# Reordering scores, weight transposes and q/k transposes within each layer-0 step of the PE schedule

A Trainium2 kernel in Tile, reviewed for correctness before it was run.

## The reference

~~~python
import math
import jax, jax.numpy as jnp
from jax import lax
import numpy as np
D_MODEL = 1024
BATCH = 1
SEQ = 1024
DEPTH = 2
HEAD_DIM = 64
N_A_LAYERS = DEPTH // 2
N_B_LAYERS = DEPTH - N_A_LAYERS
MAIN_W = (3 * D_MODEL) // 4
DIFF_HEADS = MAIN_W // (2 * HEAD_DIM)
DIFF_W = DIFF_HEADS * 2 * HEAD_DIM
SB_HEADS = MAIN_W // HEAD_DIM
SB_W = SB_HEADS * HEAD_DIM
MEM_HEADS = 4
MEM_LEN = 256
MEM_W = D_MODEL - MAIN_W
MEM_HEAD_DIM = MEM_W // MEM_HEADS
MIX_W = DIFF_W + MEM_W
A_IN = 3 * DIFF_W + MEM_W + MIX_W
B_IN = SB_W + MEM_W + MIX_W
ROPE_DIM = HEAD_DIM // 4
ROPE_THETA = 500000.0
BLOCK = 128
EPS = 1e-6
kernel_name = "yoco_diffattn_stickbreak_memory_hybrid"
def rms_norm(x, g):
    xf = x.astype(jnp.float32)
    y = xf * lax.rsqrt(jnp.mean(xf * xf, axis=-1, keepdims=True) + EPS)
    return (y * g.astype(jnp.float32)).astype(x.dtype)
def rope_cos_sin(positions):
    inv = ROPE_THETA ** (-jnp.arange(0, ROPE_DIM, 2, dtype=jnp.float32) / ROPE_DIM)
    ang = positions.astype(jnp.float32)[..., None] * inv
    return jnp.cos(ang), jnp.sin(ang)
def apply_partial_rope(x, cos, sin):
    half = ROPE_DIM // 2
    c = cos[:, :, None, None, :].astype(x.dtype)
    s = sin[:, :, None, None, :].astype(x.dtype)
    x1 = x[..., :half]
    x2 = x[..., half:ROPE_DIM]
    return jnp.concatenate([x1 * c - x2 * s, x2 * c + x1 * s, x[..., ROPE_DIM:]], axis=-1)
def diff_attention(q, k, v, lam):
    S = q.shape[3]
    scale = HEAD_DIM ** -0.5
    outs = []
    for i in range(S // BLOCK):
        s0, s1 = i * BLOCK, (i + 1) * BLOCK
        sc = jnp.einsum('bchqd,bchkd->bchqk', q[:, :, :, s0:s1], k[:, :, :, :s1]).astype(jnp.float32) * scale
        mask = (s0 + jnp.arange(BLOCK))[:, None] >= jnp.arange(s1)[None, :]
        p = jax.nn.softmax(jnp.where(mask, sc, -jnp.inf), axis=-1)
        w = p[:, 0] - lam * p[:, 1]
        outs.append(jnp.einsum('bhqk,bhkd->bhqd', w.astype(v.dtype), v[:, :, :s1]))
    return jnp.concatenate(outs, axis=2)
def stick_breaking_attention(q, k, v):
    S = q.shape[2]
    scale = HEAD_DIM ** -0.5
    outs = []
    for i in range(S // BLOCK):
        s0, s1 = i * BLOCK, (i + 1) * BLOCK
        z = jnp.einsum('bhqd,bhkd->bhqk', q[:, :, s0:s1], k[:, :, :s1]).astype(jnp.float32) * scale
        mask = (s0 + jnp.arange(BLOCK))[:, None] > jnp.arange(s1)[None, :]
        log_beta = jax.nn.log_sigmoid(z)
        log_1m = jnp.where(mask, jax.nn.log_sigmoid(-z), 0.0)
        suffix = lax.cumsum(log_1m, axis=3, reverse=True) - log_1m
        a = jnp.exp(jnp.where(mask, log_beta + suffix, -jnp.inf))
        outs.append(jnp.einsum('bhqk,bhkd->bhqd', a.astype(v.dtype), v[:, :, :s1]))
    return jnp.concatenate(outs, axis=2)
def memory_attention(qm, mem, l, mem_norm, mem_w_kv, mem_q_norm, mem_k_norm):
    B, S, _ = qm.shape
    M = mem.shape[1]
    kvm = rms_norm(mem, mem_norm[l]) @ mem_w_kv[l]
    km, vm = jnp.split(kvm, 2, axis=-1)
    km = rms_norm(km.reshape(B, M, MEM_HEADS, MEM_HEAD_DIM), mem_k_norm[l])
    vm = vm.reshape(B, M, MEM_HEADS, MEM_HEAD_DIM)
    qh = rms_norm(qm.reshape(B, S, MEM_HEADS, MEM_HEAD_DIM), mem_q_norm[l])
    sc = jnp.einsum('bshd,bmhd->bhsm', qh, km).astype(jnp.float32) * (MEM_HEAD_DIM ** -0.5)
    p = jax.nn.softmax(sc, axis=-1)
    o = jnp.einsum('bhsm,bmhd->bshd', p.astype(vm.dtype), vm)
    return o.reshape(B, S, MEM_W)
def setup_inputs(seed: int = 0) -> dict:
    key = jax.random.key(seed)
    ks = jax.random.split(key, 24)
    nrm = lambda k, shape: jax.random.normal(k, shape, jnp.float32)
    gain = lambda k, shape: 1.0 + 0.02 * nrm(k, shape)
    s_in = D_MODEL ** -0.5
    return {
        "x": nrm(ks[0], (BATCH, SEQ, D_MODEL)),
        "mem": nrm(ks[1], (BATCH, MEM_LEN, D_MODEL)),
        "positions": jnp.broadcast_to(jnp.arange(SEQ, dtype=jnp.int32), (BATCH, SEQ)),
        "a_norm": gain(ks[2], (N_A_LAYERS, D_MODEL)),
        "a_w_in": nrm(ks[3], (N_A_LAYERS, D_MODEL, A_IN)) * s_in,
        "a_q_norm": gain(ks[4], (N_A_LAYERS, HEAD_DIM)),
        "a_k_norm": gain(ks[5], (N_A_LAYERS, HEAD_DIM)),
        "a_lambda_q1": 0.1 * nrm(ks[6], (N_A_LAYERS, HEAD_DIM)),
        "a_lambda_k1": 0.1 * nrm(ks[7], (N_A_LAYERS, HEAD_DIM)),
        "a_lambda_q2": 0.1 * nrm(ks[8], (N_A_LAYERS, HEAD_DIM)),
        "a_lambda_k2": 0.1 * nrm(ks[9], (N_A_LAYERS, HEAD_DIM)),
        "a_subln": gain(ks[10], (N_A_LAYERS, 2 * HEAD_DIM)),
        "a_w_out": nrm(ks[11], (N_A_LAYERS, MIX_W, D_MODEL)) * (MIX_W ** -0.5),
        "kv_norm": gain(ks[12], (D_MODEL,)),
        "w_kv_shared": nrm(ks[13], (D_MODEL, 2 * SB_W)) * s_in,
        "b_norm": gain(ks[14], (N_B_LAYERS, D_MODEL)),
        "b_w_in": nrm(ks[15], (N_B_LAYERS, D_MODEL, B_IN)) * s_in,
        "b_w_out": nrm(ks[16], (N_B_LAYERS, MIX_W, D_MODEL)) * (MIX_W ** -0.5),
        "mem_norm": gain(ks[17], (DEPTH, D_MODEL)),
        "mem_w_kv": nrm(ks[18], (DEPTH, D_MODEL, 2 * MEM_W)) * s_in,
        "mem_q_norm": gain(ks[19], (DEPTH, MEM_HEAD_DIM)),
        "mem_k_norm": gain(ks[20], (DEPTH, MEM_HEAD_DIM)),
    }
def reference(x, mem, positions, a_norm, a_w_in, a_q_norm, a_k_norm, a_lambda_q1, a_lambda_k1,
              a_lambda_q2, a_lambda_k2, a_subln, a_w_out, kv_norm, w_kv_shared, b_norm, b_w_in,
              b_w_out, mem_norm, mem_w_kv, mem_q_norm, mem_k_norm):
    B, S, D = x.shape
    cos, sin = rope_cos_sin(positions)
    k_sb = v_sb = None
    for i in range(DEPTH):
        if i < N_A_LAYERS:
            l = i
            h = rms_norm(x, a_norm[l])
            proj = h @ a_w_in[l]
            q, k, v, qm, gate = jnp.split(
                proj, [DIFF_W, 2 * DIFF_W, 3 * DIFF_W, 3 * DIFF_W + MEM_W], axis=-1)
            q = apply_partial_rope(rms_norm(q.reshape(B, S, 2, DIFF_HEADS, HEAD_DIM), a_q_norm[l]), cos, sin)
            k = apply_partial_rope(rms_norm(k.reshape(B, S, 2, DIFF_HEADS, HEAD_DIM), a_k_norm[l]), cos, sin)
            q = q.transpose(0, 2, 3, 1, 4)
            k = k.transpose(0, 2, 3, 1, 4)
            v = v.reshape(B, S, DIFF_HEADS, 2 * HEAD_DIM).transpose(0, 2, 1, 3)
            lambda_init = 0.8 - 0.6 * math.exp(-0.3 * i)
            lam = (jnp.exp(jnp.sum(a_lambda_q1[l] * a_lambda_k1[l]).astype(jnp.float32))
                   - jnp.exp(jnp.sum(a_lambda_q2[l] * a_lambda_k2[l]).astype(jnp.float32))
                   + lambda_init)
            o = diff_attention(q, k, v, lam).transpose(0, 2, 1, 3)
            o = (rms_norm(o, a_subln[l]) * (1.0 - lambda_init)).reshape(B, S, DIFF_W)
            om = memory_attention(qm, mem, i, mem_norm, mem_w_kv, mem_q_norm, mem_k_norm)
            y = jnp.concatenate([o, om], axis=-1) * jax.nn.silu(gate)
            x = x + y @ a_w_out[l]
        else:
            j = i - N_A_LAYERS
            if i == N_A_LAYERS:
                kv = rms_norm(x, kv_norm) @ w_kv_shared
                k_s, v_s = jnp.split(kv, 2, axis=-1)
                k_sb = k_s.reshape(B, S, SB_HEADS, HEAD_DIM).transpose(0, 2, 1, 3)
                v_sb = v_s.reshape(B, S, SB_HEADS, HEAD_DIM).transpose(0, 2, 1, 3)
            h = rms_norm(x, b_norm[j])
            proj = h @ b_w_in[j]
            q, qm, gate = jnp.split(proj, [SB_W, SB_W + MEM_W], axis=-1)
            q = q.reshape(B, S, SB_HEADS, HEAD_DIM).transpose(0, 2, 1, 3)
            o = stick_breaking_attention(q, k_sb, v_sb).transpose(0, 2, 1, 3).reshape(B, S, SB_W)
            om = memory_attention(qm, mem, i, mem_norm, mem_w_kv, mem_q_norm, mem_k_norm)
            y = jnp.concatenate([o, om], axis=-1) * jax.nn.silu(gate)
            x = x + y @ b_w_out[j]
    return x
_drawn_inputs = setup_inputs
def setup_inputs(seed=0):
    import zlib
    import numpy as np
    out = dict(_drawn_inputs(seed))
    spreads = {}
    factors = {'a_norm': 3.328,
     'a_q_norm': 7.348,
     'a_k_norm': 6.316,
     'a_lambda_q1': 5.236,
     'a_lambda_k2': 8.0,
     'a_subln': 6.139,
     'kv_norm': 8.0,
     'b_norm': 8.0,
     'mem_norm': 8.0,
     'mem_q_norm': 8.0,
     'mem_k_norm': 8.0}
    for name, (base, spread) in spreads.items():
        noise = np.random.default_rng([zlib.crc32(name.encode()), seed]).standard_normal(out[name].shape)
        drawn = base * np.exp(spread * noise) if base else spread * noise
        out[name] = __import__('jax').numpy.asarray(drawn.astype(out[name].dtype))
    for name, factor in factors.items():
        out[name] = (out[name] * factor).astype(out[name].dtype)
    return out
~~~

## The kernel before

This version passed the check below.

Parts that the change does not touch are left out, as marked.

~~~python
from contextlib import ExitStack
import concourse.bass as bass
import concourse.tile as tile
from concourse import mybir
from concourse._compat import with_exitstack
from concourse.masks import make_identity
F32 = mybir.dt.float32
F32R = mybir.dt.float32r
BF16 = mybir.dt.bfloat16
AF = mybir.ActivationFunctionType
ALU = mybir.AluOpType
AX = mybir.AxisListType
PSUM = bass.MemoryType.PSUM
EPS = 1e-6
LAMBDA_INIT = 0.2
NEG = -1e30
HP = 150
NH = 6
TWO_PI = 6.283185307179586476925286766559
GA, GKV, GB, GM, GS = 0, 8, 16, 24, 40
def _parts(value, bits, n):
    import math
# ... lines 23 to 32 left out
def trunk(ctx: ExitStack, tc: tile.TileContext, xT, memT, pos, gains, vecs, wA, wAm, wAg, wAo,
          wB, wBm, wBg, wBo, wM, invf, out):
    nc = tc.nc
    P = 128
    V, S, G, T = nc.vector, nc.scalar, nc.gpsimd, nc.tensor
    cst = ctx.enter_context(tc.tile_pool(name="cst", bufs=1))
    hp = ctx.enter_context(tc.tile_pool(name="hp", bufs=2))
    wp = ctx.enter_context(tc.tile_pool(name="wp", bufs=11))
    rawp = ctx.enter_context(tc.tile_pool(name="rawp", bufs=4))
    kp = ctx.enter_context(tc.tile_pool(name="kp", bufs=3))
    vp = ctx.enter_context(tc.tile_pool(name="vp", bufs=3))
    qp = ctx.enter_context(tc.tile_pool(name="qp", bufs=4))
    ep = ctx.enter_context(tc.tile_pool(name="ep", bufs=4))
    wtp = ctx.enter_context(tc.tile_pool(name="wtp", bufs=2))
    wk = ctx.enter_context(tc.tile_pool(name="wk", bufs=2))
    sm = ctx.enter_context(tc.tile_pool(name="sm", bufs=4))
    slp = ctx.enter_context(tc.tile_pool(name="slp", bufs=5))
    drp = ctx.enter_context(tc.tile_pool(name="drp", bufs=1, space=bass.MemoryType.DRAM))
    psc = ctx.enter_context(tc.tile_pool(name="psc", bufs=3, space=PSUM))
    ppj = ctx.enter_context(tc.tile_pool(name="ppj", bufs=2, space=PSUM))
    ptr = ctx.enter_context(tc.tile_pool(name="ptr", bufs=3, space=PSUM))
    y_dr = [drp.tile([2, 8, P, 512], F32, name=f"y_dr{l}") for l in range(2)]
    kv_dr = drp.tile([P, 2, 512], F32, name="kv_dr")
    x1_dr = drp.tile([2, P, 8, 512], F32, name="x1_dr")
    ident0 = ep.tile([P, P], F32, name="ident0", tag="e")
    make_identity(nc, ident0)
    identR = cst.tile([P, P], F32R, name="identR")
    V.tensor_copy(identR, ident0)
    identF = identR.bitcast(F32)
    maskA = cst.tile([P, 512], BF16, name="maskA")
# ... lines 63 to 65 left out
    onesD = cst.tile([P, 1], F32, name="onesD")
    V.memset(onesD, 1.0 / 1024.0)
    onesV = cst.tile([P, 1], F32, name="onesV")
    V.memset(onesV, 1.0 / 128.0)
    mhalf = cst.tile([P, 8], F32, name="mhalf")
    V.memset(mhalf, -0.5)
    warm = cst.tile([P, 1], F32, name="warm")
    S.activation(warm, mhalf[:, :1], AF.Sin)
    gn = cst.tile([P, 41], F32, name="gn")
    nc.scalar.dma_start(gn, gains)
    vb = cst.tile([P, 6, 64], F32, name="vb")
    pos_i = cst.tile([P, 8], mybir.dt.int32, name="pos_i")
# ... lines 78 to 84 left out
    def load_w(src, n, gcols=(), way="pool", raw=None):
        if raw is None:
            raw = rawp.tile([P, 384], F32, name="raw", tag="raw")
            nc.sync.dma_start(raw[:, :n], src)
        w = wp.tile([P, 2, 384], F32R, name="w", tag="w")
# ... lines 90 to 103 left out
    def load_packed(src, gbase=None, way="pool"):
        ws = []
        flat = src.rearrange("p k m -> p (k m)")
        for i, k0 in enumerate((0, 3, 6)):
            n = min(3, 8 - k0)
            gc = ()
            if gbase is not None:
                gc = [(j * P, (j + 1) * P, gn[:, gbase + k0 + j:gbase + k0 + j + 1]) for j in range(n)]
            ws.append(load_w(flat[:, k0 * P:(k0 + n) * P], n * P, gc, way))
        return lambda part, kt: ws[kt // 3][:, part, (kt % 3) * P:(kt % 3 + 1) * P]
    r_t = [cst.tile([P, 8], F32, name=f"r_t{l}") for l in range(2)]
    er_t = [cst.tile([P, 8], F32, name=f"er_t{l}") for l in range(2)]
    rb = cst.tile([P, 1024], F32, name="rb")
# ... lines 117 to 121 left out
    def load_x(src, c, gbase, l, hs, parts, st=None):
        st = {} if st is None else st
        def piece(k0, m, pool):
            if k0 == 0:
                hs[c] = hp.tile([P, 2, 8, 512], F32R, name="h", tag="h")
                if l == 0:
                    st["a"] = kp.tile([P, 2, 512], F32, name="accs", tag="k")
            h = hs[c]
            xs = pool.tile([P, m, 512], F32, name="xs", tag="wT" if pool is wtp else "e")
# ... lines 131 to 144 left out
        def norms():
            ms = ptr.tile([P, 512], F32, name="ms", tag="tr")
# ... lines 147 to 151 left out
        def rows():
            t = ptr.tile([P, 512], F32, name="rows", tag="tr")
# ... lines 154 to 160 left out
    rope = cst.tile([P, 2, 8, 2, 16], F32, name="rope", tag="tab")
    cg, sg = rope[:, 0], rope[:, 1]
    keep = {}
    def stick_mask():
        m = keep["m"] = cst.tile([P, 1024], BF16, name="stick", tag="tab")
# ... lines 166 to 168 left out
    def rope_tables():
        tab = vp.tile([P, 12, 64], F32, name="tab", tag="v")
# ... lines 171 to 179 left out
        MAGIC = 12582912.0
# ... lines 181 to 209 left out
    nlam = cst.tile([P, 1], F32, name="nlam")
    def lambdas():
        lv = ep.tile([P, 6, 64], F32, name="lv", tag="e")
        nc.scalar.dma_start(lv[:, 0:4, :], vecs[6:10].partition_broadcast(P))
        t = lv[:, 4:6, :]
        d = sm.tile([P, 2], F32, name="ld", tag="ld", bufs=1)
# ... lines 216 to 221 left out
    def new_nat():
        return wk.tile([P, 4, 4, 64], F32R, name="nat", tag="nat", bufs=3)
    for t_ in [new_nat() for _ in range(3)]:
        G.memset(t_.bitcast(F32), 0.0)
    def head_sums(ps):
        sq = wk.tile([P, 256], F32, name="sq", tag="sq")
        S.activation(sq, ps[:, :256], AF.Square, scale=0.125)
        ss = sm.tile([P, 4], F32, name="ss", tag="ss")
# ... lines 230 to 248 left out
    def turn_q(nat, g):
        bank = ptr.tile([P, 512], F32, name="tb", tag="tr")
# ... lines 251 to 253 left out
        q = qp.tile([P, 4, P], F32R, name="q", tag="q")
# ... lines 255 to 257 left out
    def turn_k(nat, g):
        bank = ptr.tile([P, 512], F32, name="ta", tag="tr")
# ... lines 260 to 262 left out
    C512, C384, C256 = 648, 489, 327
    def mixed(main, fill):
        r = []
        tm, tf = sum(c for c, _ in main) or 1, sum(c for c, _ in fill) or 1
        i = j = 0
        dm = df = 0.0
        while i < len(main) or j < len(fill):
            if j >= len(fill) or (i < len(main) and dm / tm <= df / tf):
                r.append(main[i])
                i, dm = i + 1, dm + main[i][0]
            else:
                r.append(fill[j])
                j, df = j + 1, df + fill[j][0]
        return r
    def merge(main, fill):
        for _, f in mixed(main, fill):
            f()
    def mm3(o, a, b, first, last):
# ... lines 281 to 283 left out
    def P_chunks(u, b, hs):
        st = {}
        def go(kt):
            if kt == 0:
                st["ps"] = ppj.tile([P, 512], F32, name="pq", tag="pj")
            h, tok, w = hs[b // 4], slice((b % 4) * P, (b % 4 + 1) * P), u.ws[kt]
            mm3(st["ps"][:, :u.n], (h[:, 0, kt, tok], h[:, 1, kt, tok]), (w[:, 0, :u.n], w[:, 1, :u.n]),
                kt == 0, kt == 7)
# ... lines 292 to 295 left out
    def first_P(u, hs):
        st = []
        def go(kt):
            if kt == 0:
                st.extend(psc.tile([P, 512], F32, name="pq0", tag="sc") for _ in range(3))
                st.append(ptr.tile([P, 512], F32, name="pq0", tag="tr"))
            for b in range(4):
                h, tok, w = hs[0], slice(b * P, (b + 1) * P), u.ws[kt]
                mm3(st[b][:, :u.n], (h[:, 0, kt, tok], h[:, 1, kt, tok]), (w[:, 0, :u.n], w[:, 1, :u.n]),
                    kt == 0, kt == 7)
# ... lines 306 to 313 left out
    def gate_chunks(l, t, wf, hs, c, split=False):
        st = {}
        def go(kt):
            if kt == 0:
                st["ps"] = ppj.tile([P, 512], F32, name="pg", tag="pj")
# ... lines 319 to 322 left out
        def evac():
            ps = st["ps"]
            tok = slice(c * 512, c * 512 + 512)
            sl = silu[(l, t, c)] = slp.tile([P, 512], F32, name="sl", tag="sl")
            if l == 0:
                tt(V, sl, ps, rb[:, tok], ALU.mult)
                for o in (0, 256):
                    g = sl[:, o:o + 256]
                    a = wk.tile([P, 256], F32, name="ga", tag="tmp")
                    e = wk.tile([P, 256], F32, name="ge", tag="tmp")
# ... lines 333 to 354 left out
    def pieces_of(b):
        L = (b + 1) * P
        return [(o, min(512, L - o)) for o in range(0, L, 512)]
    def scores(u, c, b, i):
        o, n = pieces_of(b)[i]
        q, k = u.q[b], u.k[i]
        sc = psc.tile([P, 512], F32, name="sc", tag="sc")
        m = max(n, 256)
        T.matmul(sc[:, :m], q[:, 2 * c, :], k[:, c, :m], start=True, stop=False)
        T.matmul(sc[:, :m], q[:, 2 * c + 1, :], k[:, c, :m], start=False, stop=True)
        return sc[:, :n]
    def scores_cost(n):
        return 2 * 0.4245 * max(n, 256) + 30
    def to_wT(w, nk, wT, qo, k0=0):
        t = ptr.tile([P, 512], F32, name="tw", tag="tr")
# ... lines 370 to 376 left out
    def new_wT(n):
        return [wtp.tile([P, 2, 4, 256], F32R, name="wT", tag="wT") for _ in range(n)]
# ... lines 379 to 394 left out
    def y_split(l, c):
        if (l, c) not in splits:
            splits[(l, c)] = hp.tile([P, 2, 8, 512], F32R, name="yh", tag="h")
        return splits[(l, c)]
    def halves(l, t, c, P0, P1):
        tmp = wk.tile([P, 256], F32, name="tmp", tag="tmp")
        y = wk.tile([P, 256], F32, name="y", tag="y")
# ... lines 402 to 410 left out
    rmem = cst.tile([P, 2], F32, name="rmem")
    ermem = cst.tile([P, 2], F32, name="ermem")
    class MemUnit:
# ... lines 414 to 417 left out
        def kv_products(self, banks):
            l = self.l
            st = {}
            def go(kt):
                if kt == 0:
                    pool, tag = banks
                    st["ps"] = [pool.tile([P, 512], F32, name="pm", tag=tag) for _ in range(2)]
                    if l == 0:
                        st["acc"] = wk.tile([P, 256], F32, name="accm", tag="y")
                x = rawp.tile([P, 384], F32, name="raw", tag="raw")[:, :256]
                nc.sync.dma_start(x, memT[:, kt, :])
                g = gn[:, GM + 8 * l + kt:GM + 8 * l + kt + 1]
                hm = wp.tile([P, 2, 384], F32R, name="hm", tag="w")
# ... lines 431 to 438 left out
                both = slp.tile([P, 512], F32, name="wkv", tag="sl")
                nc.sync.dma_start(both, wM[l, :, kt, :])
                ws = [load_w(None, 256, way=("act" if l == 0 else "vector", "vector")[i], raw=both[:, 256 * i:256 * i + 256]) for i in range(2)]
                for mb in range(2):
                    tok = slice(mb * P, mb * P + P)
                    for i in range(2):
                        mm3(st["ps"][mb][:, 256 * i:256 * i + 256], (hm[:, 0, tok], hm[:, 1, tok]),
                            (ws[i][:, 0, :256], ws[i][:, 1, :256]),
                            kt == 0 and i == 0, kt == 7 and i == 1)
            def take():
                if l == 0:
                    ms = ptr.tile([P, 512], F32, name="ms", tag="tr")
# ... lines 451 to 456 left out
                for mb in range(2):
                    raw = slp.tile([P, 512], F32, name="kvp", tag="sl")
# ... lines 459 to 463 left out
        def kv_chunks(self):
            l = self.l
            st = {}
            def stats():
                self.km = kp.tile([P, 4, 256], F32R, name="km", tag="k")
                self.vm = vp.tile([P, 2, 4, 2, 64], F32R, name="vm", tag="v")
                st["nat"] = []
                for mb in range(2):
                    ps = self.kv[mb]
                    if l == 1:
                        ps = slp.tile([P, 512], F32, name="kvm", tag="sl")
# ... lines 475 to 493 left out
        def evac(self, b, ps):
            l = self.l
            rs = head_rs(ps, er_t[l][:, b:b + 1])
            A = wk.tile([P, 256], F32, name="A", tag="A")
# ... lines 498 to 510 left out
        def S(self, b):
            st = {}
            def go(i):
                if i == 0:
                    st["e"] = ep.tile([P, 1032], F32, name="e", tag="e")
                    st["l"] = sm.tile([P, 4], F32, name="ls", tag="ls")
                sc = psc.tile([P, 512], F32, name="sc", tag="sc")
                q, km = self.q[b], self.km
                for j in range(2):
                    o = sc[:, j * 256:(j + 1) * 256]
                    for s in range(2):
                        T.matmul(o, q[j][:, 2 * i + s, :], km[:, 2 * j + i, :], start=(s == 0), stop=(s == 1))
                nm = sm.tile([P, 2], F32, name="nm", tag="nm")
                V.tensor_reduce(nm, sc.rearrange("p (h m) -> p h m", h=2), AX.X, ALU.max, negate=True)
                e, ls = st["e"][:, 512 * i:512 * i + 512], st["l"][:, 2 * i:2 * i + 2]
                for j in range(2):
                    sl = slice(j * 256, (j + 1) * 256)
                    S.activation(e[:, sl], sc[:, sl], AF.Exp, bias=nm[:, j:j + 1], accum_out=ls[:, j:j + 1])
                V.reciprocal(ls, ls)
                for j in range(2):
# ... lines 531 to 537 left out
        def W(self, b):
# ... lines 539 to 544 left out
            def av(i):
                t = ptr.tile([P, 512], F32, name="av", tag="tr")
# ... lines 547 to 556 left out
    class DiffUnit:
# ... lines 558 to 561 left out
        def evac(self, b, ps, ss=None):
            if b % 4 == 0:
                self.k.append(kp.tile([P, 2, 512], F32R, name="k", tag="k"))
                self.v.append(vp.tile([P, 4, 2, P], F32R, name="v", tag="v"))
            r = r_t[0][:, b:b + 1]
            rs = head_rs(ps, er_t[0][:, b:b + 1], ss)
            A = wk.tile([P, 256], F32, name="A", tag="A")
            B = wk.tile([P, 64], F32, name="B", tag="B", bufs=1)
# ... lines 570 to 590 left out
        def S(self, b):
            L = (b + 1) * P
# ... lines 593 to 595 left out
            def go(c, i):
                if c == 0 and i == 0:
                    if b % 2 == 0:
                        self.l2[b // 2] = sm.tile([P, 2], F32, name="l2", tag="l2")
                    st["l"] = sm.tile([P, 2, 2], F32, name="lsd", tag="ls")
                if i == 0:
                    st["m"] = sm.tile([P, 2], F32, name="nmd", tag="nm")
                    st["sc"] = []
                sc = scores(self, c, b, i)
                st["sc"].append(sc)
                nm, n = st["m"], ps[i][1]
                if i < len(ps) - 1:
                    V.reduce_max(nm[:, 1:2], sc, AX.X)
                    return
                V.tensor_tensor_reduce(sc, sc, maskA[:, 512 - n:], 1.0, NEG, ALU.add, ALU.max, nm[:, 0:1])
                V.tensor_scalar(nm[:, 0:1], nm[:, 0:1], nm[:, 1:2] if two else -1.0, -1.0 if two else None,
                                ALU.max if two else ALU.mult, ALU.mult if two else ALU.bypass)
                e = ep.tile([P, 1032], F32, name="e", tag="e")
                st["e"].append(e)
                for j, (o, n) in enumerate(ps):
                    S.activation(e[:, o:o + n], st["sc"][j], AF.Exp, bias=nm[:, 0:1],
                                 accum_out=st["l"][:, j, c:c + 1])
                if c == 0:
# ... lines 619 to 623 left out
                rat = sm.tile([P, 1], F32, name="rat", tag="rat")
# ... lines 625 to 631 left out
        def W(self, b):
# ... lines 633 to 637 left out
            def av(k0, k1):
                if k0 == 0:
                    st["av"] = ptr.tile([P, 512], F32, name="av", tag="tr")
# ... lines 641 to 649 left out
                sq = wk.tile([P, 256], F32, name="sqo", tag="sq")
                S.activation(sq, o, AF.Square)
                og = wk.tile([P, 256], F32, name="og", tag="y")
                V.scalar_tensor_tensor(og, o, gn[:, GS:GS + 1], silu_cols(0, self.h, c), ALU.mult, ALU.mult)
                st["sq"], st["og"] = sq, og
            def fin1():
                sp = ptr.tile([P, 512], F32, name="st", tag="tr")
                for j in range(2):
                    T.matmul(sp[:, j:j + 1], st["sq"][:, j * P:(j + 1) * P], onesV, start=True, stop=True)
                rr = sm.tile([P, 2], F32, name="rr", tag="rr")
# ... lines 660 to 662 left out
            def fin2():
                bc = ptr.tile([P, 512], F32, name="bc", tag="tr")
# ... lines 665 to 671 left out
    class StickUnit:
# ... lines 673 to 676 left out
        def evac(self, b, ps):
            if b % 4 == 0:
                self.k.append(kp.tile([P, 2, 512], F32R, name="k", tag="k"))
                self.v.append(vp.tile([P, 4, 4, 64], F32R, name="v", tag="v"))
# ... lines 681 to 688 left out
        def S(self, bc):
            b, c = bc
            L = (b + 1) * P
            ps = pieces_of(b)
            st = {}
            def go(i):
                if i == 0:
                    st["b"] = ep.tile([P, 1032], F32, name="be", tag="e")
                    st["u"] = ep.tile([P, 1032], F32, name="u", tag="e")
                be, u = st["b"], st["u"]
                o, n = ps[i]
                sc = scores(self, c, b, i)
                S.activation(u[:, o:o + n], sc, AF.Sigmoid, scale=-0.125)
                S.activation(be[:, o:o + n], sc, AF.Sigmoid, scale=0.125)
                if i < len(ps) - 1:
                    return
                V.memset(u[:, L:L + 1], 1.0)
                with urgent():
                    G.affine_select(out=be[:, L - P:L], in_=be[:, L - P:L], pattern=[[-1, P]],
                                    compare_op=ALU.is_gt, fill=0.0, base=0, channel_multiplier=1)
                V.tensor_tensor_scan(u[:, 0:L][:, ::-1], u[:, 0:L][:, ::-1],
                                     keep["m"][:, 1024 - L:1024][:, ::-1], 1.0, ALU.mult, ALU.max)
                tt(V, be[:, :L], be[:, :L], u[:, 1:L + 1], ALU.mult)
                self.w[bc] = be
                if c == 1:
                    self.q.pop(b)
            return [(scores_cost(n), lambda i=i: go(i)) for i, (o, n) in enumerate(ps)]
        def W(self, bc):
            b, c = bc
            cc = b // 2
            r = causal_wT(self, b, bc)
            if b % 2 == 0:
                return r, [], []
            def av(k0, k1):
                if c == 0 and k0 == 0:
                    self.avt = wk.tile([P, 256], F32, name="avt", tag="tmp")
                if k0 == 0:
                    self.avp = ptr.tile([P, 512], F32, name="av", tag="tr")
                o = self.avp[:, :256]
                for kb in range(k0, k1):
                    v = self.v[kb // 4][:, kb % 4, 2 * c:2 * c + 2, :]
                    wt = self.wT[kb // 4][:, :, kb % 4, :]
                    T.matmul(o, v, wt[:, 0, :], start=(kb == 0), stop=False)
                    T.matmul(o, v, wt[:, 1, :], start=False, stop=(kb == b))
                if k1 <= b:
                    return
                if c == 0:
                    self.y = wk.tile([P, 256], F32, name="y", tag="y")
                tmp = self.avt
                lo, hi = (slice(0, 64), slice(64, 128))
                d, s_ = (lo, hi) if c == 0 else (hi, lo)
                S.copy(tmp[d, :], o[s_, :])
                tt(V, self.y[d, :], o[d, :], tmp[d, :], ALU.add)
                if c == 1:
                    tt(G, self.y, self.y, silu_cols(1, self.h, cc), ALU.mult)
                    store_y(1, self.h, cc, self.y)
            return r, [(436, lambda k=k: av(k, k + 2)) for k in range(0, b + 1, 2)], []
    def out_proj(l, c, wo):
        st = {}
        x1_st[c] = st
        def load(t):
            yh = y_split(l, c)
            ys = vp.tile([P, 2, 512], F32, name="ys", tag="v")
            nc.sync.dma_start(ys, y_dr[l][c, t:t + 2].rearrange("t p n -> p t n"))
            if l == 0:
                for j in range(2):
                    G.tensor_scalar(yh[:, 0, t + j, :], ys[:, j, :], 1.0, 0.0, ALU.mult, ALU.add)
                    tt(G, yh[:, 1, t + j, :], ys[:, j, :], yh[:, 0, t + j, :].bitcast(F32), ALU.subtract)
            else:
                S.copy(yh[:, 0, t:t + 2, :], ys)
                tt(V, yh[:, 1, t:t + 2, :], ys, yh[:, 0, t:t + 2, :].bitcast(F32), ALU.subtract)
        def go(m, i):
            if i == 0:
                st["f", m] = load_packed(wo[m], way="act" if m < 2 else "vector")
                st["ps", m] = ppj.tile([P, 512], F32, name="po", tag="pj")
                if m % 2 == 0:
                    st["res"] = vp.tile([P, 2, 512], F32, name="res", tag="v")
                    nc.sync.dma_start(st["res"], (xT[c] if l == 0 else x1_dr[c])[:, m:m + 2, :])
            f, yh, ps = st["f", m], y_split(l, c), st["ps", m]
            mm3(ps, (f(0, i), f(1, i)), (yh[:, 0, i, :], yh[:, 1, i, :]), i == 0, i == 7)
            if i == 7:
                res = st["res"][:, m % 2, :]
                tt(V, res, ps, res, ALU.add)
                if l == 0:
                    if m == 0:
                        st["a"] = kp.tile([P, 2, 512], F32, name="accs", tag="k")
                    squares(st["a"], res, m)
                    if m % 2:
                        nc.sync.dma_start(x1_dr[c, :, m - 1:m + 1, :], st["res"])
                else:
                    nc.sync.dma_start(out[c, m], res)
        return ([(0, lambda t=t: load(t)) for t in (0, 2, 4)],
                [(C512, lambda m=m, i=i: go(m, i)) for m in range(8) for i in range(8)])
    def spread(a, b):
        return [x for i in range(len(a)) for x in [a[i]] + b[i * len(b) // len(a):(i + 1) * len(b) // len(a)]]
    def plan(l, mem, hs):
        wq, wg, wm = (wA, wAg, wAm) if l == 0 else (wB, wBg, wBm)
        gl = None if l == 0 else GB
        gm = () if l == 0 else [(0, 256, GB)]
        gh = () if l == 0 else [(0, 128, GB), (128, 384, GKV)]
        U = DiffUnit if l == 0 else StickUnit
        groups = [U(h) for h in range(NH)] + [mem]
        wf, fills, ts, ss = {}, {}, {}, {}
        def add(d, n, items):
            d.setdefault(n, []).extend(items)
        def load_gate(t):
            return [(0, lambda: wf.__setitem__(t, load_packed(wg[t], gl)))]
        def load_u(u, ways=("pool",) * 8):
            u.ws = [None] * 8
            src, n, gb = (wm, 256, gm) if u is mem else (wq[u.h], 384, gh)
            def go(kt):
                gc = [(a, b, gn[:, g + kt:g + kt + 1]) for a, b, g in gb]
                u.ws[kt] = load_w(src[:, kt, :], n, gc, ways[kt])
            return [(0, lambda kt=kt: go(kt)) for kt in range(8)]
        def gates(t):
            return gate_chunks(l, t, wf, hs, 0) + gate_chunks(l, t, wf, hs, 1)
        for g, u in enumerate(groups):
            t = 6 if u is mem else u.h
            for b in range(8):
                n = 8 * g + b
                s = n - 3
                early = l == 0 and n < 4
                if g == 0:
                    if b == 0:
                        if l == 0:
                            a, hsum, e = first_P(u, hs)
                            r, more, pieces1, st0, lam, s1 = start0(u, wq[0], a, load_gate(0))
                            g0, g1 = (gate_chunks(l, t, wf, hs, c, True) for c in range(2))
                            add(fills, 0, r + more + hsum + g0[:5] + st0[:1] + g0[5:8] + pieces1 + g1[:3] + st0[1:] + g0[8:] + e + lam)
                            add(fills, 1, g1[3:8])
                            norms1 = s1[:1], s1[1:] + g1[8:]
                        else:
                            first[l] = load_u(u, ("vector", "vector", "vector", "pool") * 2)
                            add(fills, s, load_gate(0))
                    if l == 1 and b == 3:
                        add(fills, s, gates(0))
                elif b == 0:
                    gs = gates(t)
                    if u is mem:
                        a, (p, e) = mem.kv_chunks()
                        turned = p[:1] + e[:1] + p[1:] + e[1:]
                        if l == 0:
                            kv = mem.kv_products((ppj, "pj"))
                            add(fills, s, kv[:2] + spread(kv[2:], load_u(u)))
                            add(fills, s + 1, a + load_gate(6) + gs[:8] + spread(gs[8:], turned))
                        else:
                            add(fills, s - 1, a)
                            add(fills, s, spread(spread(gs, turned), load_u(u)))
                    else:
                        add(fills, s, spread(gs, load_u(u)))
                elif b == 4 and u is mem:
                    add(fills, s, load_gate(7) + gates(7))
                if not early:
                    p = P_chunks(u, b, hs)
                    if l == 0 and n == 4:
                        p = norms1[0] + p[:6] + norms1[1] + p[6:]
                    add(fills, s, p)
                if b == 5 and g + 1 < len(groups) - (l == 0):
                    add(fills, s, load_gate(6 if groups[g + 1] is mem else groups[g + 1].h))
                add(ts, 1 + n // 2 if early else n - 1, u.T(b))
                if isinstance(u, StickUnit):
                    if b % 2:
                        add(ss, n, [(u, (b - 1, 0)), (u, (b, 0))])
                        add(ss, n + 1, [(u, (b - 1, 1)), (u, (b, 1))])
                else:
                    add(ss, 2 + n // 2 if early else n, [(u, b)])
        return fills, ts, ss
    def start0(u, wq, products, more):
        pieces, stats = load_x(xT[0], 0, GA, 0, hs0, ((1, ep), (1, ep), (2, ep), (4, wtp)))
        pieces1, stats1 = load_x(xT[1], 1, GA, 0, hs0, ((4, wtp), (2, ep), (2, ep)))
        u.ws = []
        raws = []
        def w(kt):
            if kt < 4:
                u.ws.append(load_w(wq[:, kt, :], 384))
                return
            if kt % 2 == 0:
                raws.append(vp.tile([P, 2, 384], F32, name="raw2", tag="v"))
                nc.sync.dma_start(raws[-1], wq[:, kt:kt + 2, :])
            u.ws.append(load_w(None, 384, raw=raws[-1][:, kt % 2, :]))
        r = []
        for kt in range(8):
            if kt == 2:
                r.append((0, rope_tables))
            if kt in (0, 1, 2, 4):
                r.append(pieces[(0, 1, 2, 4).index(kt)])
            r.append((0, lambda kt=kt: w(kt)))
            r.append(products[kt])
        return r, more, pieces1, stats, [(0, lambdas)], stats1
    first = {}
    def run_layer(l, mem, planned, early, tail):
        fills, ts, ss = planned
        fins = []
        lag = 2 - l
        for n in range(min(fills), max(ss) + lag + 2):
            main = list(early.get(n, []))
            ws, avs = [], []
            nf = []
            for u, a in ss.get(n - lag, []):
                r, av, fin = u.W(a)
                ws.append(r)
                avs.append(av)
                nf += fin
            sc = [u.S(a) for u, a in ss.get(n, [])]
            T_ = ts.get(n, [])
            flat = lambda x: [z for y in x for z in y]
            if l == 0:
                sc = flat(sc)
                ws, avs = flat(ws), flat(avs)
                if n >= 48:
                    main += fins[:1] + ws + sc[:2] + avs + fins[1:] + sc[2:] + T_
                else:
                    main += fins[:1] + ws + T_ + sc[:2] + avs + fins[1:] + sc[2:]
            else:
                if n < 47:
                    order = [T_] + ws[:1] + sc[:1] + ws[1:2] + sc[1:2] + avs + sc[2:] + ws[2:]
                else:
                    order = ws + sc + [T_] + avs
                main += flat(order)
            fins = nf
            merge(main, fills.get(n, []) + tail.get(n, []))
        for _, f in fins:
            f()
    x1_st = {}
    hs0, hs1 = [None, None], [None, None]
    mems = [MemUnit(0), MemUnit(1)]
    NS = 8 * (NH + 1)
    def ends(l, wo):
        load0, go0 = out_proj(l, 0, wo)
        load1, go1 = out_proj(l, 1, wo)
        tail = {NS - 5: load0, NS - 3: go0[0:6] + go0[8:14], NS - 2: go0[6:8] + go0[14:24],
                NS - 1: go0[24:36], NS: load1 + go0[36:48], NS + 1: go0[48:64]}
        return tail, go0[64:], go1
    tail, go0, go1 = ends(0, wAo)
    run_layer(0, mems[0], plan(0, mems[0], hs0), {}, tail)
    planned = plan(1, mems[1], hs1)
    kv = mems[1].kv_products((psc, "sc"))
    p0, s0 = load_x(x1_dr[0], 0, None, 1, hs1, ((2, ep),) * 4, x1_st[0])
    p1, s1 = load_x(x1_dr[1], 1, None, 1, hs1, ((2, ep),) * 4, x1_st[1])
    rest = p0 + go1[:24] + s0[:1] + go1[24:32] + s0[1:] + go1[32:57] + first[1] + go1[57:]
    merge(kv, go0 + rest[:-8])
    merge([], rest[-8:])
    merge([], p1)
    stick_mask()
    tail, go0, go1 = ends(1, wBo)
    run_layer(1, mems[1], planned, {-1: s1[:1], 0: s1[1:]}, tail)
    merge([], go0 + go1)
def _layout(inputs):
    import numpy as np
    f = {k: np.asarray(v) for k, v in inputs.items()}
    c = np.ascontiguousarray
    def kt(w):
        return w.reshape(8, 128, -1).transpose(1, 0, 2)
    def mt(w):
        return c(w.reshape(8, 128, 8, 128).transpose(2, 1, 0, 3))
    a = {}
    x = f["x"][0]
    a["xT"] = c(x.reshape(2, 512, 8, 128).transpose(0, 3, 2, 1))
    a["memT"] = c(kt(f["mem"][0].T))
    a["pos"] = c(f["positions"][0].reshape(8, 128).T)
    cols = [f["a_norm"][0], f["kv_norm"], f["b_norm"][0], f["mem_norm"][0], f["mem_norm"][1]]
    a["gains"] = c(np.concatenate([v.reshape(8, 128).T for v in cols] + [f["a_subln"][0][:, None]], axis=1))
    a["vecs"] = c(np.stack([f["a_q_norm"][0], f["a_k_norm"][0], f["mem_q_norm"][0], f["mem_k_norm"][0],
                            f["mem_q_norm"][1], f["mem_k_norm"][1], f["a_lambda_q1"][0],
                            f["a_lambda_k1"][0], f["a_lambda_q2"][0], f["a_lambda_k2"][0]]))
    w = f["a_w_in"][0]
    heads = []
    for h in range(6):
        s = [w[:, o + k * 384 + h * 64:o + k * 384 + h * 64 + 64] for o in (0, 768) for k in (0, 1)]
        heads.append(kt(np.concatenate(s + [w[:, 1536 + h * 128:1536 + h * 128 + 128]], axis=1)))
    a["wA"] = c(np.stack(heads))
    a["wAm"] = c(kt(w[:, 2304:2560]))
    a["wAg"] = mt(w[:, 2560:3584])
    a["wAo"] = mt(f["a_w_out"][0])
    w, s = f["b_w_in"][0], f["w_kv_shared"]
    heads = []
    for h in range(6):
        o = slice(h * 128, h * 128 + 128)
        heads.append(kt(np.concatenate([w[:, :768][:, o], s[:, :768][:, o], s[:, 768:][:, o]], axis=1)))
    a["wB"] = c(np.stack(heads))
    a["wBm"] = c(kt(w[:, 768:1024]))
    a["wBg"] = mt(w[:, 1024:2048])
    a["wBo"] = mt(f["b_w_out"][0])
    a["wM"] = c(np.stack([kt(f["mem_w_kv"][l]) for l in range(2)]))
    a["invf"] = (np.float32(500000.0) ** (-np.arange(0, 16, 2, dtype=np.float32) / np.float32(16))).astype(np.float32)
    return a
_INS = ["xT", "memT", "pos", "gains", "vecs", "wA", "wAm", "wAg", "wAo", "wB", "wBm", "wBg", "wBo", "wM", "invf"]
def kernel(**inputs):
    import numpy as _np
    import concourse.bacc as _bacc
    import concourse.tile as _tile
    from concourse import mybir as _mybir
    from concourse.bass_utils import run_bass_kernel_spmd as _run
    lay = _layout(inputs)
    nc = _bacc.Bacc("TRN2", target_bir_lowering=False, num_devices=1)
    arrays, args = {}, []
    for name in _INS:
        a = lay[name]
        arrays[f"in_{name}_dram"] = a
        args.append(nc.dram_tensor(f"in_{name}_dram", a.shape, _mybir.dt.from_np(a.dtype), kind="ExternalInput").ap())
    args.append(nc.dram_tensor("out_0_dram", (2, 8, 128, 512), _mybir.dt.from_np(_np.dtype("float32")), kind="ExternalOutput").ap())
    with _tile.TileContext(nc, schedule_with_timeline_sim=True) as tc:
        with tc.manual_schedule(engines={_mybir.EngineType.PE}):
            trunk(tc, *args)
    r = _run(nc, [arrays], core_ids=[0])
    o = r.results[0]["out_0_dram"]
    return _np.ascontiguousarray(o.transpose(0, 3, 1, 2).reshape(1, 1024, 1024))
~~~

## The change

PE executes in the order the code emits, so the order of the pieces inside a step decides how early ACT and DVE receive work. The change moves the score matmuls of a layer-0 step ahead of the transposes of the weights from two steps back. The max, exp and ratio chain of the new block can then run while PE does the transposes and the value products. In the memory-attention steps (n >= 48) one score group is issued first and the other after the value products.

~~~diff
--- before.py
+++ after.py
@@ -895,11 +895,11 @@
             if l == 0:
                 sc = flat(sc)
                 ws, avs = flat(ws), flat(avs)
                 if n >= 48:
-                    main += fins[:1] + ws + sc[:2] + avs + fins[1:] + sc[2:] + T_
+                    main += fins[:1] + sc[:1] + ws + avs + fins[1:] + sc[1:] + T_
                 else:
-                    main += fins[:1] + ws + T_ + sc[:2] + avs + fins[1:] + sc[2:]
+                    main += fins[:1] + sc[:2] + ws + T_ + avs + fins[1:] + sc[2:]
             else:
                 if n < 47:
                     order = [T_] + ws[:1] + sc[:1] + ws[1:2] + sc[1:2] + avs + sc[2:] + ws[2:]
                 else:
~~~

## The check

The check is the build for the chip, then a run in the instruction-level simulator with its race detector on. The run must end, and the outputs must be finite and agree with the reference within bounds. The ways it can end:

A. it passes
B. a data race: two accesses to the same memory (SBUF, PSUM or DRAM) that nothing orders, a PSUM bank conflict among them
C. a semaphore race: a wait that different increments can meet, or an increment or clear that is not ordered with a wait and can change what the wait sees
D. deadlock or hang: instructions wait on each other for ever, whether the build finds the cycle, the simulator stops, or the run times out
E. NaN or inf turns up in an output or on the way
F. wrong values: finite, but they differ from the reference by more than the check allows
G. a read of memory that was never written or still holds another tile's data, or an access out of bounds
H. the build refuses the kernel: no space, an operand or instruction that the hardware rules do not allow, or a check of the builder such as low-precision accumulation
I. the chip stops the program with an error

## The review, before the run

Only PE order within a layer-0 step changes. For n < 48 the order was `ws + T_ + sc[:2] + avs`. It is now `sc[:2] + ws + T_ + avs`. `merge` keeps the order of `main`, so on PE `sc[:2]` now really precedes `T_`.

**k tiles (least trusted).** `scores` does not read only the n valid keys. It sets `m = max(n, 256)` and multiplies by `k[:, c, :m]`. Two blocks have a 128-wide last piece:
- Block b=0 has n=128 and reads columns 0..255 of `u.k[0]`.
- Block b=4 has L=640. Its second piece has n=128 and reads columns 0..255 of `u.k[1]`.

Columns 128..255 belong to block b+1 and are filled by `u.T(b + 1)`. `add(ts, 1 + n // 2 if early else n - 1, u.T(b))` puts T(b+1) in the same step as S(b). Before the change, `T_` stood ahead of `sc[:2]`, so those columns were written and Tile ordered the read after the copy. Now they are not.

- **Step 4, unit 0:** ts[4] holds T(5) and ss[4] holds S(4). `sc[:2]` is (c0,i0),(c0,i1). The second reads `k[1][:, 0, 128:256]`, while only T(4) has written that tile.
- **Step 8, unit 1:** S(0) has two items, so both c=0 and c=1 read columns 128..255 of the new `k[0]` before T(1).

The pattern recurs at b=0 of units 1 to 5 and b=4 of every unit. S(0) of unit 0 is safe, since T(0) and T(1) are both in ts[1].

The `kp` slots rotate with bufs=3 among `accs`, `k` and `km`. The unread-yet-unwritten columns therefore hold an earlier tile's bytes, or NaN fill if the slot is fresh. Tile adds no wait, because no earlier write of that tile covers them. T(b+1) merely gains a write-after-read wait.

The values would be harmless, since `return sc[:, :n]` drops the extra columns. The simulator refuses the read itself. No visible line clears `k` after `kp.tile`, though parts of `evac` are hidden. One reason for doubt: `nat` is zeroed once for its three slots and seems to rely on those zeros surviving in later tiles.

**ep slots (4).** For b<4, two e tiles now come before `ws`: w(n-2), w(n-1), e0, e1 make exactly 4. Memory steps hold 3.

Step 3 leaves w0, w1, w2 and e0 of S(3), with e1 of S(3) waiting for W(0). In step 4 that pending score bank plus the two of S(4) make 3 `psc` banks, exactly bufs=3. PE then reaches W(0) and frees w0. This is tight but has no cycle.

**PSUM.** The relative order of `ptr` users (fins, ws, T_, avs) is unchanged in both branches. `psc` users keep their order, and `ppj` is untouched. Tile supplies the semaphores and bank ordering.

**q tiles.** q for S(b) comes from T(b) one step earlier. At most 3 slots are live, against 4 in the pool.

**wT, v, l2.** `ws` still precedes `avs`, and the next step's `ws` follows it. The v slots are released by `avs` as before. At most three l2 tiles are live, against 4 slots.

**Memory branch.** `km` is 256 wide and complete before step 48, so scoring first is safe there. `T_` was already last.

**out_proj tail.** It needs the memory value products of step 53 at step 54, and that boundary has not moved.

**Numerics.** No arithmetic changes.

Chances: A 28%, B 2%, C 1%, D 5%, E 6%, F 2%, G 54%, H 1%, I 1%.

Forecast: G.

## The result

The version read memory that it had not written, or went out of bounds.

~~~text
RuntimeError: Attempt to read data for sbuf tensor k_662 (id: 96) accessed memory that's potentially conflicting with
  - accs_148 (line 128, id: 29)
~~~

## The repair

A later version passed the same check. Against the failing version:

~~~diff
--- before.py
+++ after.py
@@ -892,19 +892,20 @@
             sc = [u.S(a) for u, a in ss.get(n, [])]
             T_ = ts.get(n, [])
             flat = lambda x: [z for y in x for z in y]
             if l == 0:
                 sc = flat(sc)
                 ws, avs = flat(ws), flat(avs)
                 if n >= 48:
                     main += fins[:1] + sc[:1] + ws + avs + fins[1:] + sc[1:] + T_
                 else:
-                    main += fins[:1] + sc[:2] + ws + T_ + avs + fins[1:] + sc[2:]
+                    x = [T_, []] if n % 4 == 0 or n < 4 else [[], T_]
+                    main += fins[:1] + x[0] + sc[:2] + ws + x[1] + avs + fins[1:] + sc[2:]
             else:
                 if n < 47:
                     order = [T_] + ws[:1] + sc[:1] + ws[1:2] + sc[1:2] + avs + sc[2:] + ws[2:]
                 else:
                     order = ws + sc + [T_] + avs
                 main += flat(order)
             fins = nf
             merge(main, fills.get(n, []) + tail.get(n, []))
         for _, f in fins:
~~~

## Why

The fault is the new order for n < 48, `fins[:1] + sc[:2] + ws + T_ + avs`, meeting an over-wide read in `scores`. The line `m = max(n, 256)` and the operand `k[:, c, :m]` make a 128-key piece read 256 columns of its k tile. The extra 128 columns hold the keys of block b+1.

Two blocks have such a piece. Block b=0 has L=128. Block b=4 has L=640, cut into 512 and 128. The other lengths give last pieces of 256, 384 or 512, where m equals n and nothing beyond the block is read.

The steps come from `plan`. `add(ts, 1 + n // 2 if early else n - 1, u.T(b))` puts T(4) in step 3 and T(5) in step 4. `add(ss, 2 + n // 2 if early else n, [(u, b)])` puts S(4) in step 4. In steps 2 and 3 the scores are those of blocks 0 to 3. Their columns are all written by T(0) to T(3) in steps 1 and 2, so those steps are safe in either order.

Step 4 is the first bad one. S(4) begins with (c=0, i=0) and (c=0, i=1), and both lie in `sc[:2]`. The second reads columns 0 to 255 of `u.k[1]`. T(4) has written columns 0 to 127, and T(5) now follows on PE.

Columns 128 to 255 therefore still belong to the slot's earlier tile. Pool `kp` has three slots under tag "k", shared by `accs`, `k` and `km`. Counting the printed lines and gaps, line 128 is `st["a"] = kp.tile([P, 2, 512], F32, name="accs", tag="k")` in `load_x`. That is the tile the tool names, and it has the same shape as k. Tile added no wait for those columns, because no earlier write of this k tile covers them. The old order had `ws + T_ + sc[:2]`, so T(5) came first.

The repair's `x = [T_, []] if n % 4 == 0 or n < 4 else [[], T_]`, with `x[0]` ahead of `sc[:2]`, removes the fault. The steps with n % 4 == 0 are those of blocks 0 and 4 once the early steps are over. There T(b+1) is emitted before S(b), and Tile orders the read after the write.

This is a cure: the bytes read are now the next block's keys. The over-wide matmul stays, and its surplus columns are still dropped. In the remaining steps `sc[:2]` keeps its place ahead of `ws` and `T_`, and there m equals n.

The `n < 4` clause is not needed for this read, by the count above. Its purpose is not shown. The `n >= 48` line is the same in the failing and the repaired version, so it has no part in the fault.

The message does not print the step. That `k_662` is `u.k[1]` of unit 0 rests on step 4 holding the first uncovered read in PE order. Step 8 would show the same fault on `k[0]` of unit 1. Which of the two `load_x` accumulators is `accs_148` is not settled.

## On a chip

Probably only the checker objects: the stale columns would affect only score columns 128 to 255 of that PSUM tile, and `return sc[:, :n]` drops them. This rests on the code and on the Trainium skill's page "TensorE: Matmul & The Clock Gate", by which each rhs column streamed in yields its own output column; a chip run of this version is not shown (not run).

## The review in hindsight

The forecast and the cause were both right. The deciding step was not accepting that S(b) needs only keys up to block b. The review took the operand width from `m = max(n, 256)`, found the two blocks with a 128-wide last piece, and then looked up in which step T(b+1) is placed.

That gave step 4 of unit 0 and step 8 of unit 1. Its list of b=0 and b=4 blocks matches the repair's `n % 4 == 0`. It also listed `accs` among the tiles sharing the slots, which the message confirms.

One weak spot is real. The review left "or NaN fill if the slot is fresh" open and named no earlier owner for the step-4 tile. Counting first writes in `kp` would have made a used slot likely: two `accs` from `load_x` and `k[0]` of unit 0 come before `k[1]`, for three slots.

## What to carry to other kernels

When a change moves a consumer ahead of a producer, compare the width the instruction actually reads, not the width whose result is kept. An operand rounded up to a minimum size, as in `max(n, 256)`, may depend on a later block's write that only the old emission order supplied. Tile orders a read after writes already emitted, so a read emitted before its write can find the slot's previous tile, and for a matmul operand like this one the simulator refuses such a read even when the surplus result is thrown away. Work through the pieces whose size falls below the minimum, the short last piece of a longer block included, since the others will look correct.
